# A change to a kernel

A Trainium2 kernel in raw Bass. Each change is traced through the code before it is run; then its result is given, and at the end why.

## The inputs

From the reference program:

~~~python
D_MODEL = 1024
BATCH = 1
SEQ = 1024
DEPTH = 1
DEC_BATCH = 8
DEC_SEQ = 4
PAST_LEN = 1024
PAGE_SIZE = 128
MIX_WIDTH = D_MODEL
ATTN_WIDTH = MIX_WIDTH // 2
CONV_WIDTH = MIX_WIDTH - ATTN_WIDTH
N_HEADS = 4
N_SUB = 2 * N_HEADS
HEAD_DIM = ATTN_WIDTH // N_SUB
CONV_K = 3
ROPE_THETA = 10000.0
Q_BLOCK = 128
PROJ_COLS = 3 * ATTN_WIDTH + 3 * CONV_WIDTH
N_GROUPS = 4
EXP_PER_GROUP = 8
N_EXPERTS = N_GROUPS * EXP_PER_GROUP
TOP_K_EXP = 2
D_EXPERT = D_MODEL // 4
NORM_EPS = 1e-6
SUBLN_EPS = 1e-5
kernel_name = 'hymba_diffattn_shortconv_hmoe_adaln_step'
~~~

The reference program's inputs, by name, type and shape:

~~~text
x_prompt: float32 [1, 1024, 1024]
x_sample: float32 [8, 4, 1024]
cache_k: float32 [1, 80, 128, 8, 64]
cache_v: float32 [1, 80, 128, 4, 128]
state_conv: float32 [1, 8, 2, 512]
page_table: int32 [8, 8]
c_prompt: float32 [1, 1024]
c_sample: float32 [8, 1024]
w_ada: float32 [1, 1024, 6144]
b_ada: float32 [1, 6144]
ln_mix: float32 [1, 1024]
w_in: float32 [1, 1024, 3072]
lam_q1: float32 [1, 64]
lam_k1: float32 [1, 64]
lam_q2: float32 [1, 64]
lam_k2: float32 [1, 64]
subln_g: float32 [1, 128]
w_conv: float32 [1, 3, 512]
w_out: float32 [1, 1024, 1024]
ln_ffn: float32 [1, 1024]
w_router_grp: float32 [1, 1024, 4]
b_router_grp: float32 [1, 4]
w_router_exp: float32 [1, 1024, 32]
b_router_exp: float32 [1, 32]
w_gate: float32 [1, 32, 1024, 256]
w_up: float32 [1, 32, 1024, 256]
w_down: float32 [1, 32, 256, 1024]
ln_final: float32 [1024]
~~~

## The kernel

This version passes the check below. Parts that the changes do not touch are left out, as marked.

~~~python
from contextlib import ExitStack
import concourse.bass as bass
import numpy as np
from concourse import mybir
F32 = mybir.dt.float32
F32R = mybir.dt.float32r
I32 = mybir.dt.int32
ALU = mybir.AluOpType
ACT = mybir.ActivationFunctionType
AX_X = mybir.AxisListType.X
P = 128
D = 1024
DC = D // P
SEQ = 1024
NSEQ, LNEW = 8, 4
NSAMP = NSEQ * LNEW
NT = SEQ // P + 1
TOK = SEQ + NSAMP
AW = 512
HEADS, SUBS, HD = 4, 8, 64
PAGES = 8
NG, EPG = 4, 8
NE = NG * EPG
FE = 256
FC = FE // P
MAXT = 2 * TOK // P + NE
MAXT += MAXT % 2
TCOLS = MAXT + 2
NOROW = 1 << 16
LAM_INIT = 0.2
NORM_EPS, SUBLN_EPS = 1e-6, 1e-5
SCALE = HD ** -0.5
NEG = -1e30
TB = TOK // 3
CUW = 2 + SEQ + NSEQ * (2 + LNEW)
_C = {}
# ... lines 37 to 42 left out
NCONST = _n
def constants():
    c = np.zeros((P, NCONST), np.float32)
    def put(name, v):
        a, b = _C[name]
        c[:v.shape[0], a:b] = v.reshape(v.shape[0], -1)
# ... lines 49 to 75 left out
def build(nc, consts, x_prompt, x_sample, cache_k, cache_v, state_conv, page_table, c_prompt, c_sample,
# ... lines 77 to 97 left out
    down_v = w_down[0].rearrange("e (p c) n -> e p c n", c=FC)
    with ExitStack() as ctx:
        K = 1024
        def at(name, off_bytes, shape, dt=F32):
            return nc.alloc_sbuf_tensor_at(name, shape, dt, offset=BASE + off_bytes)
        BASE = -(-nc.sbuf_base // 64) * 64
        psum = ctx.enter_context(nc.psum_tensor("psum", [P, 8, 512], F32))
        def sem(name):
            return ctx.enter_context(nc.semaphore(name))
        O_AB, O_X, O_W, O_H, O_VKQ, O_MA = 8 * K, 24 * K, 60 * K, 108 * K, 141 * K, 189 * K
# ... lines 108 to 111 left out
        def C(name, rows=P):
            a, b = _C[name]
            return cst[0:rows, a:b]
# ... lines 115 to 118 left out
        WADA = (O_MA, O_MA + 8 * K, O_H + 9 * K, O_H + 17 * K, O_H + 25 * K, O_VKQ + 34 * K)
# ... lines 120 to 170 left out
        otmp = at("otmp", O_H + 31 * K, [P, 512])
        rt = at("rt", O_H, [P, 3300])
        lsel = [at(f"lsel{i}", O_MA + 4 * K + 512 * i, [P, P]) for i in range(4)]
        hsel = [at(f"hsel{i}", O_MA + 6 * K + 256 * i, [P, TCOLS]) for i in range(4)]
        xrow = at("xrow", O_MA, [P, TCOLS], I32)
        yidx = at("yidx", O_MA + 256, [P, TCOLS], I32)
        plan = at("plan", O_MA + 10 * K, [1, TCOLS + 2], I32)
        cw = at("cw", O_MA + 768, [P, 2, NT])
        vmap = at("vmap", O_MA + 8 * K, [P, 3, TCOLS])
        wgu = [at(f"wgu{i}", O_W + 16 * K * i, [P, 2, DC, FE]) for i in range(2)]
        wdn = [at(f"wdn{i}", O_W + 32 * K + 8 * K * i, [P, FC, D]) for i in range(2)]
        wguL = [at(f"wguL{i}", O_W + 16 * K * i, [P, 2, DC, FE]) for i in range(2)]
        wdnL = [at(f"wdnL{i}", O_W + 32 * K + 8 * K * i, [P, FC, D]) for i in range(2)]
        wguH = [at(f"wguH{i}", O_VKQ + 16 * K * i, [P, 2, DC, FE]) for i in range(2)]
        wdnH = [at(f"wdnH{i}", O_VKQ + 32 * K + 8 * K * i, [P, FC, D]) for i in range(2)]
# ... lines 186 to 188 left out
        xgH = [at(f"xgH{i}", O_H + 4 * K * i, [P, DC, P]) for i in range(2)]
        xgL = [at(f"xgL{i}", O_H + 8 * K + 4 * K * i, [P, DC, P]) for i in range(2)]
        th = [at(f"th{i}", O_H + 16 * K + K * i, [P, FE]) for i in range(2)]
        hid = [at(f"hid{i}", O_H + 18 * K + K * i, [P, FE]) for i in range(2)]
        hidH = [at(f"hidH{i}", O_H + 20 * K + K * i, [P, FC, P]) for i in range(2)]
        hidL = [at(f"hidL{i}", O_H + 22 * K + K * i, [P, FC, P]) for i in range(2)]
# ... lines 195 to 211 left out
        R, off = {}, 0
        for name, n in (("ohs", NT * NE), ("oh1", NT * NE), ("oh2", NT * NE), ("el", NT * NE), ("ta", NT * NE), ("tb", NT * NE),
                        ("base", NT * NE), ("gm", NT), ("gs", NT * NG), ("ge", NT * NG), ("gsum", NT), ("gp", NT),
                        ("eq4", NT * NG), ("ohg", NT * NG), ("pen", NT * NG), ("mn", NT), ("m1", NT), ("m2", NT), ("dd", NT), ("ee", NT),
                        ("ws", NT), ("cnt", NE), ("nt", NE), ("inca", NE), ("incb", NE), ("first", NE), ("slot", 2 * NT),
                        ("lo", 2 * NT), ("hi", 2 * NT), ("pcol", 1)):
            R[name] = rt[:, off:off + n]
            off += n
        assert off <= 3300
        MID = TCOLS
        ones = at("ones", O_H + 15 * K, [P, P])
        slot_i = at("slot_i", O_H + 14 * K + 256, [P, 2 * NT], I32)
        slot_lo = at("slot_lo", O_H + 14 * K, [P, 2 * NT], I32)
        slot_hi = at("slot_hi", O_H + 14 * K + 128, [P, 2 * NT], I32)
        names = """const_in cond_in bias_in wada_in0 wada_in1 wada_in2 cond_th cond_act condT_ps condT_sb ada_ps ada_sb gain_done
        mod_out mix_rows_in lam_in lam_exp lam_done wqkv_in x_in0 x_in1 x_in2 ssq_done rstd_done h_done hT_ps hT_sb q_ps k_ps v_ps
# ... lines 228 to 238 left out
        S = {n: sem(n) for n in names}
        block = ctx.enter_context(nc.Block())
        def rows(t):
            return P if t < NT - 1 else NSAMP
        def mixT(c, lo, n):
            return (mixA if c < 4 else mixC)[:, c % 4, lo:lo + n]
        MOD = {"shift_a": 0, "scale_a": 1, "gate_a": 2, "shift_f": 3, "scale_f": 4, "gate_f": 5}
        def load_mod(eng, name, dst_p, dst_s, s):
            a = MOD[name] * D
            eng.dma_start(dst_p[:, :], mod_dram[0, a:a + D].partition_broadcast(P)).then_inc(s, 16)
            for i in range(NSEQ):
                eng.dma_start(dst_s[LNEW * i:LNEW * i + LNEW, :],
                              mod_dram[1 + i, a:a + D].partition_broadcast(LNEW)).then_inc(s, 16)
        ROWSEMS = 16 * (1 + NSEQ)
        def expert_steps(eng, step, mid):
            for b in range(2):
                step(b, b, 0, True, 2)
            with eng.Fori(0, mid) as m:
                for b in range(2):
                    step(2 * m + (2 + b), b, m + 1, False, 2)
            for b in range(2):
                step(2 * mid + (2 + b), b, mid + 1, False, 1 - b)
        def r32(ap):
            return ap.bitcast(F32R)
        W = S
        @block.sync
        def _(sp):
            sp.dma_start(cst[:, :], consts).then_inc(S["const_in"], 16)
            sp.dma_start(cond[0:1, :], c_prompt).then_inc(S["cond_in"], 16)
# ... lines 268 to 308 left out
            def page_of(s, p):
                return sp.value_load(pt_sb[0:1, s * PAGES + p:s * PAGES + p + 1], min_val=0, max_val=kc.shape[0] - 1)
            def load_keys(s):
                for g in range(2):
                    n = 2 * s + g
                    if n >= 3:
                        sp.wait_ge(W["kp_ps"], 4 * (n - 2))
                    for j in range(4):
                        page = page_of(s, 4 * g + j)
                        sp.dma_start(kseq[n % 3][:, j, :], kc[bass.ds(page, 1)].rearrange("o p c -> p (o c)")).then_inc(S[f"kseq_in{n % 3}"], 16)
            def load_values(s):
                if s >= 2:
                    sp.wait_ge(W["do_ps"], s - 1)
                for p in range(PAGES):
                    page = page_of(s, p)
                    sp.dma_start(vseq[s % 2][:, p, :], vc[bass.ds(page, 1)].rearrange("o p c -> p (o c)")).then_inc(S[f"vseq_in{s % 2}"], 16)
                sp.dma_start(vnew[s % 2][:, :], vs_out[LNEW * s:LNEW * s + LNEW, :]).then_inc(S[f"vseq_in{s % 2}"], 16)
            load_keys(0)
# ... lines 327 to 341 left out
            for t in range(NT):
# ... lines 343 to 345 left out
                sp.dma_start(x1[0:rows(t), t, :], src).then_inc(S["sub2_rows_in"], 16)
            def load_gate_up(e, b):
                sp.dma_start(wgu[b][:, 0, :, :], gate_v[bass.ds(e, 1)].rearrange("o p c n -> p (o c) n")).then_inc(S[f"wgate_in{b}"], 16)
                sp.dma_start(wgu[b][:, 1, :, :], up_v[bass.ds(e, 1)].rearrange("o p c n -> p (o c) n")).then_inc(S[f"wup_in{b}"], 16)
            sp.wait_ge(W["x1_done"], 2 * NT)
            load_gate_up(0, 0)
            sp.wait_ge(W["h2_done"], NT)
            load_mod(sp, "gate_f", gate_fp, gate_fs, S["fin_rows_in"])
            sp.dma_start(lnfin[:, :], ln_final.partition_broadcast(P)).then_inc(S["fin_rows_in"], 16)
            sp.wait_ge(W["plan_done"], 1)
            mid = sp.value_load(plan[0:1, MID:MID + 1], min_val=NE // 2 - 2, max_val=MAXT // 2 - 2)
            def load_weights(j, b, i, first, left):
                if left:
                    if not (first and b == 0):
                        sp.wait_ge(W["gu_ps"], j)
                    load_gate_up(sp.value_load(plan[0:1, bass.ds(j + 1, 1)], min_val=0, max_val=NE - 1), 1 - b)
                e = sp.value_load(plan[0:1, bass.ds(j, 1)], min_val=0, max_val=NE - 1)
                if not first:
                    sp.wait_ge(W["y_ps"], j - 1)
                sp.dma_start(wdn[b][:, :, :], down_v[bass.ds(e, 1)].rearrange("o p c n -> p (o c) n")).then_inc(S[f"wdn_in{b}"], 16)
            expert_steps(sp, load_weights, mid)
            for b in range(2):
                sp.wait_ge(W[f"y_out{b}"], 16 * mid + 32)
                sp.sem_inc(S["go_on"], 1)
            def load_pair(t):
                n = rows(t)
                for k in range(2):
                    a = TOK * k + P * t
                    sp.dma_start(yg[t % 3][k][0:n, :], y_dram[a:a + n, :]).then_inc(S[f"yg_in{t % 3}"], 16)
# ... lines 375 to 388 left out
        def bank(b, n=512, rows_=P):
            return psum[0:rows_, b, 0:n]
        def page_scores(pe, s, p):
            n = s * PAGES + p
            pe.wait_ge(W["kp_sb"], n + 1)
            if p == 0 and s >= 2:
                pe.wait_ge(W["dexp_done"], 2 * s - 2)
            for c in range(4):
                last = nc.tensor.matmul(psum[0:32, 2 * (s % 2) + p // 4, P * (p % 4):P * (p % 4) + P], qbd[:, s, c, :], kTp[n % 2][:, c, :],
                                        start=(c == 0), stop=(c == 3))
            last.then_inc(S["dscore_ps"], 1)
        @block.tensor
        def _(pe):
# ... lines 402 to 416 left out
            def x_transposes(t):
                pe.wait_ge(W["h_done"], t + 1)
                if t >= 1:
                    pe.wait_ge(W["hT_sb"], t)
                n = rows(t)
                for c in range(DC):
                    last = tr(psum[:, c // 4, P * (c % 4):P * (c % 4) + n], hrow[t % 2][0:n, P * c:P * c + P], ident[0:n, 0:n])
                last.then_inc(S["hT_ps"], 1)
            def qk_transposes(t):
                n = rows(t)
                for name, src, b in (("q", qrow, 5), ("k", krow, 6)):
                    pe.wait_ge(W[f"{name}_done"], t + 1)
                    if t >= 1:
                        pe.wait_ge(W[f"{name}T_sb"], t)
                    for h in range(HEADS):
                        last = tr(psum[:, b, P * h:P * h + n], src[t % 2][0:n, P * h:P * h + P], ident[0:n, 0:n])
                    last.then_inc(S[f"{name}T_ps"], 1)
# ... lines 434 to 450 left out
            def state_transposes():
                pe.wait_ge(W["state_in"], 32)
                pe.wait_ge(W["qT_sb"], NT)
                pe.wait_ge(W["kT_sb"], NT)
                for i in range(4):
                    tr(psum[:, 6, 16 * i:16 * i + 16], state_sb[:, P * i:P * i + P], ident[0:16, 0:16])
                    last = tr(psum[:, 6, 64 + 4 * i:64 + 4 * i + 3], wconv_sb[:, P * i:P * i + P], ident[0:3, 0:3])
                last.then_inc(S["state_ps"], 1)
                pe.wait_ge(W["v_done"], NT)
                pe.wait_ge(W["k_done"], NT)
# ... lines 461 to 487 left out
            def weighted_values(w):
                i, h = divmod(w, HEADS)
                pe.wait_ge(W["adT_sb"], w + 1)
                if h == 0 and i >= 2:
                    pe.wait_ge(W["attT_sb"], i - 1)
                for kt in range(i + 1):
                    last = mm(psum[:, 6 + i % 2, P * h:P * h + P], adT[:, kt, :], v_sb[:, kt, P * h:P * h + P], start=(kt == 0), stop=(kt == i))
                last.then_inc(S["o_ps"], 1)
            def att_transposes(i):
                pe.wait_ge(W["att_done"], i + 1)
                for h in range(HEADS):
                    last = tr(psum[:, 6 + i % 2, P * h:P * h + P], attrow[:, P * h:P * h + P], ident)
                last.then_inc(S["attT_ps"], 1)
# ... lines 501 to 572 left out
            def router(t):
                n = rows(t)
                pe.wait_ge(W["h2_done"], t + 1)
                if t >= 1:
                    pe.wait_ge(W["h2T_sb"], t)
                for c in range(DC):
                    last = tr(psum[:, 4 + c // 4, P * (c % 4):P * (c % 4) + n], h2row[t % 2][0:n, P * c:P * c + P], ident[0:n, 0:n])
                last.then_inc(S["h2T_ps"], 1)
            def logits_of(t):
                n = rows(t)
                pe.wait_ge(W["h2T_sb"], t + 1)
                if t >= 1:
                    pe.wait_ge(W["lg_done"], t)
                for c in range(DC):
                    last = mm(psum[0:n, 6, 0:NG + NE], h2T[t % 2][:, c, 0:n], wrt[:, c, :], start=(c == 0), stop=(c == DC - 1))
                last.then_inc(S["lg_ps"], 1)
# ... lines 589 to 608 left out
            mm(psum[:, 0, 0:NT * NE], C("upper"), ohs, start=True, stop=True)
            mm(psum[:, 1, 0:NT * NE], ones[:, :], ohs, start=True, stop=True).then_inc(S["cnt_ps"], 1)
            pe.wait_ge(W["tcols_done"], 1)
            tr(psum[0:1, 7, 0:P], R["pcol"], ident).then_inc(S["plan_ps"], 1)
# ... lines 613 to 617 left out
            mid = pe.value_load(plan[0:1, MID:MID + 1], min_val=NE // 2 - 2, max_val=MAXT // 2 - 2)
            def three_passes(out, xH, xL, wH, wL, chunks):
                parts = ((xH, wH), (xH, wL), (xL, wH))
                for c in range(chunks):
                    for k, (x, w) in enumerate(parts):
                        ins = mm(out, r32(x(c)), r32(w(c)), start=(c == 0 and k == 0), stop=(c == chunks - 1 and k == 2))
                return ins
            def gather_transposes(b):
                for c in range(DC):
                    last = tr(psum[:, c // 4, P * (c % 4):P * (c % 4) + P], xg[b][:, c:D:DC], ident)
                last.then_inc(S["xgT_ps"], 1)
            def down_products(j, b, i):
                pe.wait_ge(W["hidL_done"], j + 1)
                pe.wait_ge(W["wdnL_done"], j + 1)
                for n in range(2):
                    a = slice(512 * n, 512 * n + 512)
                    last = three_passes(psum[:, 5 + n, :], lambda c: hidH[b][:, c, :], lambda c: hidL[b][:, c, :],
                                        lambda c: wdnH[b][:, c, a], lambda c: wdnL[b][:, c, a], FC)
                last.then_inc(S["y_ps"], 1)
            def expert_products(j, b, i, first, left):
                pe.wait_ge(W["xgL_done"], j + 1)
                pe.wait_ge(W["wguL_done"], 2 * j + 2)
                three_passes(psum[:, 2 + b, :].rearrange("p (g n) -> p g n", g=2), lambda c: xgH[b][:, c, :], lambda c: xgL[b][:, c, :],
                             lambda c: wguH[b][:, :, c, :], lambda c: wguL[b][:, :, c, :], DC).then_inc(S["gu_ps"], 1)
                if left:
                    pe.wait_ge(W[f"xg_in{1 - b}"], 16 * (i + 1 + b))
                    gather_transposes(1 - b)
                if not (first and b == 0):
                    if not (first and b == 1):
                        pe.wait_ge(W["y_done"], j - 1)
                    down_products(j - 1, 1 - b, i)
                pe.wait_ge(W["hid_done"], j + 1)
                for c in range(FC):
                    last = tr(psum[:, 4, P * c:P * c + P], hid[b][:, c:FE:FC], ident)
                last.then_inc(S["hidT_ps"], 1)
            pe.wait_ge(W["xg_in0"], 16)
            gather_transposes(0)
            expert_steps(pe, expert_products, mid)
            pe.wait_ge(W["y_done"], 2 * mid + 3)
            down_products(2 * mid + 3, 1, mid + 1)
        def bc(ap, shape, axes):
            for a in axes:
                ap = ap.unsqueeze(a)
            return ap.to_broadcast(shape)
        @block.scalar
        def _(act):
            A = nc.scalar.activation
            steps = [0]
            def link(ins):
                steps[0] += 1
                ins.then_inc(S["act_step"], 1)
                act.wait_ge(S["act_step"], steps[0])
# ... lines 670 to 673 left out
            def squares(t):
                n = rows(t)
                act.wait_ge(W[f"x_in{t % 3}"], 16 * (t // 3 + 1))
                if t >= 1:
                    act.wait_ge(W["ssq_done"], t)
                A(junk[0:n, :], xin[t % 3][0:n, :], ACT.Square, accum_out=ssq[0:n, t:t + 1]).then_inc(S["ssq_done"], 1)
            def copy_hT(t):
                n = rows(t)
                act.wait_ge(W["hT_ps"], t + 1)
                nc.scalar.copy(hT[:, :, P * t:P * t + n], psum[:, 0:2, :].rearrange("p b (c n) -> p (b c) n", c=4)[:, :, 0:n]).then_inc(S["hT_sb"], 1)
            act.wait_ge(W["mod_out"], 16)
            load_mod(act, "shift_a", shift_p, shift_s, S["mix_rows_in"])
# ... lines 686 to 689 left out
            for t in range(NT):
# ... lines 691 to 698 left out
                dst = v_sb[:, t, :] if t < NT - 1 else vs_row[0:n, :]
                nc.scalar.copy(dst, psum[0:n, 4, :]).then_inc(S["v_done"], 1)
                for u in ([t - 1] if t >= 1 else []) + ([t] if t == NT - 1 else []):
                    m = rows(u)
                    for name, dst, dst_s, b in (("q", qT, qTs, 5), ("k", kT, kTs, 6)):
                        act.wait_ge(W[f"{name}T_ps"], u + 1)
                        to = dst[:, :, P * u:P * u + P] if u < NT - 1 else dst_s[:, :, :]
                        nc.scalar.mul(to, psum[:, b, :].rearrange("p (h n) -> p h n", h=HEADS)[:, :, 0:m],
                                      SCALE if name == "q" else 1.0).then_inc(S[f"{name}T_sb"], 1)
            for i in range(4):
                for tb in range(3):
                    n = 3 * i + tb
                    act.wait_ge(W["cv_ps"], n + 1)
                    if n >= 1:
                        act.wait_ge(W["cu_done"], n)
                    nc.scalar.copy(cg_sb[:, :], psum[:, 3 * (n % 2) + 1, 0:TB]).then_inc(S["cg_sb_s"], 1)
                    if tb == 0 and i >= 1:
                        act.wait_ge(W["conv_done"], 2 * i)
                    nc.scalar.copy(bg_sb[:, TB * tb:TB * tb + TB], psum[:, 3 * (n % 2), 0:TB]).then_inc(S["bg_sb_s"], 1)
            pe2 = [pexp, pexp2]
            def exps(w, u):
                nk = P * (w // HEADS + 1)
                act.wait_ge(W["nmax_done"], 2 * w + u + 1)
                if w >= 2:
                    act.wait_ge(W["adiff_done"], w - 1)
                src = psum[:, 2 * u:2 * u + 2, :].rearrange("p b n -> p (b n)")[:, 0:nk]
                k = 2 * (w % 2) + u
                A(pe2[w % 2][:, u, 0:nk], src, ACT.Exp, bias=nm[:, k:k + 1], accum_out=ls[:, k:k + 1]).then_inc(S["exp_done"], 1)
            def head_squares(i):
                act.wait_ge(W["o_ps"], 4 * i + 4)
                if i >= 1:
                    act.wait_ge(W["att_done"], i)
                for h in range(HEADS):
                    if h or i:
                        act.wait_ge(W["ssqh_done"], 4 * i + h)
                    A(ajunk[:, 0:P], psum[:, 6 + i % 2, P * h:P * h + P], ACT.Square, scale=r1s[i % 2][:, h:h + 1],
                      accum_out=hss[:, h:h + 1]).then_inc(S["ssqh_done"], 1)
            def copy_attT(i):
                act.wait_ge(W["attT_ps"], i + 1)
                nc.scalar.copy(mixA[:, :, P * i:P * i + P], psum[:, 6 + i % 2, :].rearrange("p (h n) -> p h n", h=HEADS)).then_inc(S["attT_sb"], 1)
            act.wait_ge(W["cv_ps"], 12)
            exps(0, 0)
            exps(0, 1)
            for w in range(8 * HEADS):
# ... lines 743 to 745 left out
                act.wait_ge(W["adT_ps"], w + 1)
                nc.scalar.copy(adT[:, 0:i + 1, :], psum[:, 4:6, :].rearrange("p b (c n) -> p (b c) n", c=4)[:, 0:i + 1, :]).then_inc(S["adT_sb"], 1)
                if w + 1 < 8 * HEADS:
                    exps(w + 1, 1)
                if w == 2:
                    act.wait_ge(W["nc_ps"], 1)
                    nc.scalar.copy(nc_row[:, :], psum[0:18, 7, :]).then_inc(S["nc_sb"], 1)
                if h == 1 and i >= 1:
                    head_squares(i - 1)
# ... lines 755 to 758 left out
            for s in range(NSEQ):
                for p in range(PAGES):
                    n = s * PAGES + p
                    act.wait_ge(W["kp_ps"], n + 1)
                    if n >= 2:
                        act.wait_ge(W["dscore_ps"], n - 1)
                    nc.scalar.copy(kTp[n % 2][:, :, :], psum[:, 4 + n % 2, :].rearrange("p (c n) -> p c n", c=4)).then_inc(S["kp_sb"], 1)
                act.wait_ge(W["dmax_done"], s + 1)
                if s >= 2:
# ... lines 768 to 773 left out
            for h in range(HEADS):
                nc.scalar.copy(orow[:, h, :], psum[32 * h:32 * h + 32, 6, P * h:P * h + P]).then_inc(S["oT_sb"], 1)
            act.wait_ge(W["oT_sb"], 4)
            for h in range(HEADS):
# ... lines 778 to 780 left out
            act.wait_ge(W["attsT_ps"], 1)
            nc.scalar.copy(mixA[:, :, SEQ:TOK], psum[:, 5, 0:HEADS * NSAMP].rearrange("p (h n) -> p h n", h=HEADS)).then_inc(S["attsT_sb"], 1)
            def copy_h2T(t):
                n = rows(t)
                act.wait_ge(W["h2T_ps"], t + 1)
                if t >= 2:
                    act.wait_ge(W["lg_ps"], t - 1)
                nc.scalar.copy(h2T[t % 2][:, :, 0:n], psum[:, 4:6, :].rearrange("p b (c n) -> p (b c) n", c=4)[:, :, 0:n]).then_inc(S["h2T_sb"], 1)
            for t in range(NT):
                n = rows(t)
                if t >= 1:
                    copy_h2T(t - 1)
                act.wait_ge(W["x1_done"], 2 * t + 2)
                if t >= 1:
                    act.wait_ge(W["ssq2_done"], t)
                A(ojunk[0:n, :], x1[0:n, t, :], ACT.Square, accum_out=ss2[0:n, t:t + 1]).then_inc(S["ssq2_done"], 1)
            copy_h2T(NT - 1)
            def lead_gate_up(j, b, i):
                for g in range(2):
                    act.wait_ge(W[f"{('wgate', 'wup')[g]}_in{b}"], 16 * i + 16)
                    nc.scalar.copy(r32(wguH[b][:, g, :, :]), wgu[b][:, g, :, :]).then_inc(S["wguH_done"], 1)
            lead_gate_up(0, 0, 0)
            act.wait_ge(W["rexp_in"], 1)
            A(R["ge"], R["gs"], ACT.Exp).then_inc(S["rexp_done"], 1)
            act.wait_ge(W["rexp_in"], 2)
            A(R["ee"], R["dd"], ACT.Exp).then_inc(S["rexp_done"], 1)
            act.wait_ge(W["plan_done"], 1)
            mid = act.value_load(plan[0:1, MID:MID + 1], min_val=NE // 2 - 2, max_val=MAXT // 2 - 2)
            def lead_rows(b):
                nc.scalar.copy(r32(xgH[b][:, :, :]), psum[:, 0:2, :].rearrange("p b (c n) -> p (b c) n", c=4)).then_inc(S["xgH_done"], 1)
            def copy_y(j, b, i, stored):
                act.wait_ge(W["y_ps"], j + 1)
                if stored:
                    act.wait_ge(W[f"y_out{b}"], 16 * i)
                nc.scalar.copy(yrow[b][:, :], psum[:, 5:7, :].rearrange("p b n -> p (b n)")).then_inc(S["y_done"], 1)
            def expert_copies(j, b, i, first, left):
                if left:
                    lead_gate_up(j + 1, 1 - b, i + b)
                act.wait_ge(W["gu_ps"], j + 1)
                A(th[b][:, :], psum[:, 2 + b, 0:FE], ACT.Tanh, scale=0.5).then_inc(S["th_done"], 1)
                if left:
                    act.wait_ge(W["xgT_ps"], j + 2)
                    lead_rows(1 - b)
                act.wait_ge(W[f"wdn_in{b}"], 16 * i + 16)
                nc.scalar.copy(r32(wdnH[b][:, :, :]), wdn[b][:, :, :]).then_inc(S["wdnH_done"], 1)
                if not (first and b == 0):
                    copy_y(j - 1, 1 - b, i - 1 + b, not first)
                act.wait_ge(W["hidT_ps"], j + 1)
                nc.scalar.copy(r32(hidH[b][:, :, :]), psum[:, 4, 0:FE].rearrange("p (c n) -> p c n", c=FC)).then_inc(S["hidH_done"], 1)
            act.wait_ge(W["xgT_ps"], 1)
            lead_rows(0)
            expert_steps(act, expert_copies, mid)
            copy_y(2 * mid + 3, 1, mid + 1, True)
            def scaled(t):
                n = rows(t)
                act.wait_ge(W[f"yg_in{t % 3}"], 32 * (t // 3 + 1))
                y0 = yg[t % 3][0][0:n, :]
                nc.scalar.mul(y0, y0, cw[0:n, 0, t:t + 1]).then_inc(S["scaled_done"], 1)
# ... lines 839 to 848 left out
        def _(dve):
            TT, TS, STT = nc.vector.tensor_tensor, nc.vector.tensor_scalar, nc.vector.scalar_tensor_tensor
            RED = nc.vector.tensor_reduce
            steps = [0]
            def link(ins):
                steps[0] += 1
                ins.then_inc(S["dve_step"], 1)
                dve.wait_ge(S["dve_step"], steps[0])
# ... lines 857 to 880 left out
            def mod_row(t, which):
                return (which[0] if t < NT - 1 else which[1])[0:rows(t), :]
            def make_h(t):
                n = rows(t)
                dve.wait_ge(W["rstd_done"], t + 1)
                if t >= 2:
                    dve.wait_ge(W["hT_ps"], t - 1)
                h = hrow[t % 2][0:n, :]
                link(STT(h, xin[t % 3][0:n, :], rstd[0:n, t:t + 1], mod_row(t, (scale_p, scale_s)), ALU.mult, ALU.mult))
                TT(h, h, mod_row(t, (shift_p, shift_s)), ALU.add).then_inc(S["h_done"], 1)
# ... lines 891 to 949 left out
            def maxima(w, u):
                i = w // HEADS
                dve.wait_ge(W["s_ps"], 2 * w + u + 1)
                diag = scores[:, u, P * i:P * i + P]
                TT(diag, diag, C("mask"), ALU.add).then_inc(S["mask_done"], 1)
                dve.wait_ge(W["mask_done"], 2 * w + u + 1)
                k = 2 * (w % 2) + u
                RED(nm[:, k:k + 1], scores[:, u, 0:P * (i + 1)], AX_X, ALU.max, negate=True).then_inc(S["nmax_done"], 1)
            def attention_rows(i):
                dve.wait_ge(W["rstdh_done"], i + 1)
                if i >= 1:
                    dve.wait_ge(W["attT_ps"], i)
                link(TT(hsc, r1s[i % 2], hrs, ALU.mult))
                for h in range(HEADS):
                    last = STT(attrow[:, P * h:P * h + P], psum[:, 6 + i % 2, P * h:P * h + P], hsc[:, h:h + 1], gsub, ALU.mult, ALU.mult)
                last.then_inc(S["att_done"], 1)
# ... lines 966 to 999 left out
            def sample_maxima(s):
                b = s % 2
                dve.wait_ge(W["ds_ps"], s + 1)
                TT(snew[b][:, :], psum[0:32, 7, 256:256 + LNEW], C("dmask", 32), ALU.add).then_inc(S["dnew_done"], 1)
                dve.wait_ge(W["dnew_done"], s + 1)
                RED(dmx[:, 0:1], psum[0:32, 2 * b:2 * b + 2, :].rearrange("p b n -> p (b n)"), AX_X, ALU.max)
                link(RED(dmx[:, 1:2], snew[b][:, :], AX_X, ALU.max))
                link(TT(dmx[:, 2:3], dmx[:, 0:1], dmx[:, 1:2], ALU.max))
                TS(dmx[:, 3 + b:4 + b], dmx[:, 2:3], -1.0, None, ALU.mult).then_inc(S["dmax_done"], 1)
            def sample_weights(s):
                b = s % 2
                dve.wait_ge(W["da_ps"], s + 1)
                seq = [aTs[b][:, :, :].rearrange("p n (h x) -> p n h x", h=HEADS)[:, :, :, LNEW * r:LNEW * r + LNEW] for r in (s - 2, s)] if s >= 2 else [
                    None, aTs[b][:, :, :].rearrange("p n (h x) -> p n h x", h=HEADS)[:, :, :, LNEW * s:LNEW * s + LNEW]]
                if s >= 2:
                    dve.wait_ge(W["do_ps"], s - 1)
                    nc.vector.memset(seq[0], 0.0)
                nc.vector.tensor_copy(seq[1][:, 0:PAGES], psum[:, 7, 0:16 * PAGES].rearrange("p (n h q) -> p n h q", n=PAGES, h=HEADS))
                nc.vector.tensor_copy(seq[1][0:LNEW, PAGES], psum[0:LNEW, 7, 16 * PAGES:16 * PAGES + 16].rearrange("p (h q) -> p h q", h=HEADS)).then_inc(S["da_sb"], 1)
            def sample_pairs(s):
                dve.wait_ge(W["dexp_done"], 2 * s + 2)
                link(TT(dl[:, 2:3], dl[:, 0:1], dl[:, 1:2], ALU.add))
                link(nc.vector.reciprocal(dr[:, 0:1], dl[:, 2:3]))
                link(TT(dr[:, 1:2], dr[:, 0:1], sgn, ALU.mult))
                TS(pairs[s % 2][:, :], C("pair", 32), dr[:, 1:2], None, ALU.mult).then_inc(S["pair_done"], 1)
# ... lines 1025 to 1038 left out
            def make_h2(t):
                n = rows(t)
                dve.wait_ge(W["rstd2_done"], t + 1)
                if t >= 2:
                    dve.wait_ge(W["h2T_ps"], t - 1)
                    dve.wait_ge(W[f"h2_out{t % 2}"], 16 * (t // 2))
                h = h2row[t % 2][0:n, :]
                link(STT(h, x1[0:n, t, :], rs2[0:n, t:t + 1], mod_row(t, (scale_p, scale_s)), ALU.mult, ALU.mult))
                TT(h, h, mod_row(t, (shift_p, shift_s)), ALU.add).then_inc(S["h2_done"], 1)
            def take_logits(t):
                n = rows(t)
                dve.wait_ge(W["lg_ps"], t + 1)
                TT(logit[0:n, t, :], psum[0:n, 6, 0:NG + NE], brt[0:n, :], ALU.add).then_inc(S["lg_done"], 1)
# ... lines 1052 to 1077 left out
            LG, LE = logit[:, :, 0:NG], logit[:, :, NG:NG + NE]
            iota4, iota32 = C("iota")[:, 0:NG], C("iota")[:, 0:NE]
            def first_max(eq, oh, scores_, top, k, iota, mn):
                link(RED(top, scores_, AX_X, ALU.max))
                link(TT(eq, scores_, bc(top, [P, NT, k], (2,)), ALU.is_equal))
                link(STT(eq, eq, -64.0, bc(iota, [P, NT, k], (1,)), ALU.mult, ALU.add))
                link(RED(mn, eq, AX_X, ALU.min))
                link(TT(oh, eq, bc(mn, [P, NT, k], (2,)), ALU.is_equal))
            first_max(r3("eq4", NG), r3("ohg", NG), LG, R["gm"], NG, iota4, R["mn"])
            TT(r3("gs", NG), LG, bc(R["gm"], [P, NT, NG], (2,)), ALU.subtract).then_inc(S["rexp_in"], 1)
            link(TS(R["pen"], R["ohg"], -NEG, NEG, ALU.mult, ALU.add))
            el4 = R["el"].rearrange("p (t g e) -> p t g e", g=NG, e=EPG)
# ... lines 1090 to 1092 left out
            first_max(r3("ta", NE), r3("oh2", NE), r3("el", NE), R["m2"], NE, iota32, R["mn"])
            TT(R["dd"], R["m2"], R["m1"], ALU.subtract).then_inc(S["rexp_in"], 1)
            for k in ("oh1", "oh2"):
                link(TT(r3(k, NE), r3(k, NE), bc(C("valid"), [P, NT, NE], (2,)), ALU.mult))
# ... lines 1097 to 1123 left out
            pcol = R["pcol"]
            link(RED(pcol, R["ta"][:, 0:NE], AX_X, ALU.add))
            TS(pcol, pcol, float(NE - 1), None, ALU.min).then_inc(S["tcols_done"], 1)
            link(TS(R["mn"][0:1, 0:1], inc[0:1, NE - 1:NE], -3.0, None, ALU.add))
            link(nc.vector.tensor_copy(plan[0:1, MID + 1:MID + 2], R["mn"][0:1, 0:1]))
            link(TS(plan[0:1, MID:MID + 1], plan[0:1, MID + 1:MID + 2], 1, None, ALU.logical_shift_right))
            dve.wait_ge(W["plan_ps"], 1)
            nc.vector.tensor_copy(plan[0:1, 0:TCOLS], psum[0:1, 7, 0:TCOLS]).then_inc(S["plan_done"], 1)
            link(TT(base, psum[:, 0, 0:NT * NE].rearrange("p (t e) -> p t e", e=NE), base, ALU.add))
            link(STT(base, bc(R["first"], [P, NT, NE], (1,)), float(P), base, ALU.mult, ALU.add))
            slot = R["slot"].rearrange("p (t k) -> p t k", k=2)
            for k, name in enumerate(("oh1", "oh2")):
                link(TT(r3("ta", NE), r3(name, NE), base, ALU.mult))
                link(RED(slot[:, :, k], r3("ta", NE), AX_X, ALU.add))
            link(nc.vector.tensor_copy(slot_i[:, :], R["slot"]))
# ... lines 1139 to 1151 left out
            link(TS(vmap[:, 1, :], psum[:, 2, 0:TCOLS], TOK + 0.5, float(-TOK), ALU.is_gt, ALU.mult))
            link(STT(vmap[:, 0, :], psum[:, 2, 0:TCOLS], -1.0, vmap[:, 0, :], ALU.add, ALU.add))
            link(TT(vmap[:, 1, :], vmap[:, 1, :], vmap[:, 0, :], ALU.add))
            link(nc.vector.tensor_copy(xrow[:, :], vmap[:, 1, :]))
            nc.vector.tensor_copy(yidx[:, :], vmap[:, 0, :]).then_inc(S["plan_done"], 1)
            mid = dve.value_load(plan[0:1, MID:MID + 1], min_val=NE // 2 - 2, max_val=MAXT // 2 - 2)
            def rest_gate_up(j, b, g):
                dve.wait_ge(W["wguH_done"], 2 * j + g + 1)
                TT(r32(wguL[b][:, g, :, :]), wgu[b][:, g, :, :], wguH[b][:, g, :, :], ALU.subtract).then_inc(S["wguL_done"], 1)
            def rest_rows(j, b):
                dve.wait_ge(W["xgH_done"], j + 1)
                TT(r32(xgL[b][:, :, :]), psum[:, 0:2, :].rearrange("p b (c n) -> p (b c) n", c=4), xgH[b][:, :, :],
                   ALU.subtract).then_inc(S["xgL_done"], 1)
            def expert_rests(j, b, i, first, left):
                if left:
                    rest_gate_up(j + 1, 1 - b, 0)
                dve.wait_ge(W["th_done"], j + 1)
                STT(gated[b][:, :], th[b][:, :], 1.0, psum[:, 2 + b, 0:FE], ALU.add, ALU.mult).then_inc(S["m_dve_step"], 1)
                dve.wait_ge(S["m_dve_step"], j + 1)
                STT(hid[b][:, :], gated[b][:, :], 0.5, psum[:, 2 + b, FE:2 * FE], ALU.mult, ALU.mult).then_inc(S["hid_done"], 1)
                if left:
                    rest_gate_up(j + 1, 1 - b, 1)
                    rest_rows(j + 1, 1 - b)
                dve.wait_ge(W["wdnH_done"], j + 1)
                TT(r32(wdnL[b][:, :, :]), wdn[b][:, :, :], wdnH[b][:, :, :], ALU.subtract).then_inc(S["wdnL_done"], 1)
                dve.wait_ge(W["hidH_done"], j + 1)
                TT(r32(hidL[b][:, :, :]), psum[:, 4, 0:FE].rearrange("p (c n) -> p c n", c=FC), hidH[b][:, :, :],
                   ALU.subtract).then_inc(S["hidL_done"], 1)
            for g in range(2):
                rest_gate_up(0, 0, g)
            rest_rows(0, 0)
            expert_steps(dve, expert_rests, mid)
            def finish(t):
                n = rows(t)
                dve.wait_ge(W["rstd3_done"], t + 1)
                if t >= 2:
                    dve.wait_ge(W[f"fin_out{t % 2}"], 16 * (t // 2))
                STT(fin[t % 2][0:n, :], x1[0:n, t, :], rs2[0:n, t:t + 1], lnfin[0:n, :], ALU.mult, ALU.mult).then_inc(S["fin_done"], 1)
# ... lines 1190 to 1201 left out
        def _(pool):
            steps = [0]
            def link(ins):
                steps[0] += 1
                ins.then_inc(S["pool_step"], 1)
                pool.wait_ge(S["pool_step"], steps[0])
            def inverse_root(dst, src, width, eps, done):
                link(nc.gpsimd.tensor_scalar(src, src, 1.0 / width, eps, ALU.mult, ALU.add))
                n, m = src.shape
                nc.gpsimd.tensor_tensor(dst, src, C("half", n).to_broadcast([n, m]), ALU.pow).then_inc(done, 1)
            def store_mod(a, b, blocks, gains):
                pool.wait_ge(W["ada_sb"], blocks)
                pool.wait_ge(W["gain_done"], gains)
                pool.dma_start(mod_dram[:, a:b], mod[:, a:b]).then_inc(S["mod_out"], 16)
            store_mod(0, 2 * D, 4, 1)
            def root(t):
                n = rows(t)
                pool.wait_ge(W["ssq_done"], t + 1)
                inverse_root(rstd[0:n, t:t + 1], ssq[0:n, t:t + 1], D, NORM_EPS, S["rstd_done"])
# ... lines 1221 to 1223 left out
            for t in range(NT):
# ... lines 1225 to 1230 left out
                pool.dma_start(ko, krow[t % 2][0:n, :]).then_inc(S[f"kv_out{t % 2}"], 16)
                pool.dma_start(vo, v_sb[:, t, :] if t < NT - 1 else vs_row[0:n, :]).then_inc(S[f"kv_out{t % 2}"], 16)
            def pad_queries(i):
                if i >= 2:
                    pool.wait_ge(W["s_ps"], 8 * (i - 1))
                link(nc.gpsimd.tensor_copy(qz[i % 2][0:64, 0, :, :], qT[0:64, :, P * i:P * i + P]))
                nc.gpsimd.tensor_copy(qz[i % 2][64:P, 1, :, :], qT[64:P, :, P * i:P * i + P]).then_inc(S["qz_done"], 1)
                pool.wait_ge(W["qz_done"], i + 1)
# ... lines 1239 to 1268 left out
            def gather_rows(j, b):
                nc.gpsimd.tensor_copy(gidx[b][:, :], xrow[:, bass.ds(j, 1)]).then_inc(S["gidx_done"], 1)
                pool.wait_ge(W["gidx_done"], j + 1)
                pool.sem_inc(S["go_on"], 1)
                nc.gpsimd.indirect_dma_start(xg[b][:, :], None, h2_dram, bass.IndirectOffsetOnAxis(ap=gidx[b][:, 0:1], axis=0),
                                             bounds_check=TOK - 1, oob_is_err=False).then_inc(S[f"xg_in{b}"], 16)
            def scatter_rows(j, b):
                pool.wait_ge(W["y_done"], j + 1)
                pool.sem_inc(S["go_on"], 1)
                nc.gpsimd.tensor_copy(sidx[b][:, :], yidx[:, bass.ds(j, 1)]).then_inc(S["sidx_done"], 1)
                pool.wait_ge(W["sidx_done"], j + 1)
                pool.sem_inc(S["go_on"], 1)
                nc.gpsimd.indirect_dma_start(y_dram, bass.IndirectOffsetOnAxis(ap=sidx[b][:, 0:1], axis=0), yrow[b][:, :], None,
                                             bounds_check=2 * TOK - 1, oob_is_err=False).then_inc(S[f"y_out{b}"], 16)
            def move_rows(j, b, i, first, left):
                if left == 2:
                    pool.wait_ge(W["xgT_ps"], j + 1)
                    pool.sem_inc(S["go_on"], 1)
                    gather_rows(j + 2, b)
                if not (first and b == 0):
                    scatter_rows(j - 1, 1 - b)
# ... lines 1290 to 1297 left out
_INS = ['x_prompt', 'x_sample', 'cache_k', 'cache_v', 'state_conv', 'page_table', 'c_prompt', 'c_sample',
        'w_ada', 'b_ada', 'ln_mix', 'w_in', 'lam_q1', 'lam_k1', 'lam_q2', 'lam_k2', 'subln_g', 'w_conv', 'w_out',
        'ln_ffn', 'w_router_grp', 'b_router_grp', 'w_router_exp', 'b_router_exp', 'w_gate', 'w_up', 'w_down', 'ln_final']
_OUTS = [(1, SEQ, D), (NSEQ, LNEW, D), (1, 1, SEQ, SUBS, HD), (1, 1, SEQ, HEADS, 2 * HD), (1, 1, 2, AW),
         (1, NSEQ, LNEW, SUBS, HD), (1, NSEQ, LNEW, HEADS, 2 * HD), (1, NSEQ, 2, AW)]
def kernel(**inputs):
# ... lines 1304 to 1307 left out
    args.append(nc.dram_tensor("in_consts_dram", [P, NCONST], F32, kind="ExternalInput").ap())
    for name in _INS:
        a = np.ascontiguousarray(inputs[name])
        arrays[f"in_{name}_dram"] = a
        args.append(nc.dram_tensor(f"in_{name}_dram", a.shape, mybir.dt.from_np(a.dtype), kind="ExternalInput").ap())
    for i, shape in enumerate(_OUTS):
        args.append(nc.dram_tensor(f"out_{i}_dram", shape, F32, kind="ExternalOutput").ap())
    args.append(nc.dram_tensor("mod_scratch", [NSEQ + 1, 6 * D], F32, kind="Internal").ap())
    args.append(nc.dram_tensor("h2_scratch", [TOK, D], F32, kind="Internal").ap())
    args.append(nc.dram_tensor("y_scratch", [2 * TOK, D], F32, kind="Internal").ap())
# ... lines 1318 to 1321 left out
~~~

## The check

Each version is built for the chip and then run in the instruction-level simulator with its race detector on. The run must end, and the outputs must be finite and agree with the reference within bounds. A version can fail by a data race, a semaphore race, a deadlock, NaN or inf, wrong values, a read of memory that it has not written, or a refusal by the build. The simulator fills memory that was never written with NaN and refuses most reads of bytes that still belong to an earlier tile. The race detector takes semaphore waits and drains, with what follows from them, as order. Queue order serves between TensorE's matmuls and transposes, except in the row-tile case below; on another engine it does not order a compute instruction's write after an earlier compute instruction's read, whatever the distance. It also counts as data races, when nothing orders them, two engines on one PSUM bank and 32-partition quadrant, reads included; two matmuls from different row tiles of one tiling mode into one bank and quadrant; and two Pool instructions in which different Q7 cores both read or both write the same 16 partitions, the cores being counted from each operand's start partition. A wait on an engine's compute instruction covers its earlier compute instructions. Most reads of SBUF or PSUM bytes last written under another tensor's name are refused, padding included.

## Change 1, to the kernel above

~~~diff
--- before.py
+++ after.py
@@ -174,7 +174,7 @@
         hsel = [at(f"hsel{i}", O_MA + 6 * K + 256 * i, [P, TCOLS]) for i in range(4)]
         xrow = at("xrow", O_MA, [P, TCOLS], I32)
         yidx = at("yidx", O_MA + 256, [P, TCOLS], I32)
-        plan = at("plan", O_MA + 10 * K, [1, TCOLS + 2], I32)
+        plan = at("plan", O_MA + 10 * K, [1, TCOLS + NE + 2], I32)
         cw = at("cw", O_MA + 768, [P, 2, NT])
         vmap = at("vmap", O_MA + 8 * K, [P, 3, TCOLS])
         wgu = [at(f"wgu{i}", O_W + 16 * K * i, [P, 2, DC, FE]) for i in range(2)]
@@ -218,7 +218,7 @@
             R[name] = rt[:, off:off + n]
             off += n
         assert off <= 3300
-        MID = TCOLS
+        INC, MID = TCOLS, TCOLS + NE
         ones = at("ones", O_H + 15 * K, [P, P])
         slot_i = at("slot_i", O_H + 14 * K + 256, [P, 2 * NT], I32)
         slot_lo = at("slot_lo", O_H + 14 * K, [P, 2 * NT], I32)
@@ -258,6 +258,15 @@
                     step(2 * m + (2 + b), b, m + 1, False, 2)
             for b in range(2):
                 step(2 * mid + (2 + b), b, mid + 1, False, 1 - b)
+        def expert_of(eng, j):
+            return eng.value_load(plan[0:1, bass.ds(j, 1)], min_val=0, max_val=NE - 1)
+        def step_of(e, before):
+            return (e - before + NE) & 1
+        def in_slot(eng, e, body, new=1):
+            for slot in range(2):
+                bit = (e + (1 - slot)) & 1
+                with eng.Fori(0, (bit + new) >> 1):
+                    body(slot)
         def r32(ap):
             return ap.bitcast(F32R)
         W = S
@@ -352,18 +361,23 @@
             sp.wait_ge(W["h2_done"], NT)
             load_mod(sp, "gate_f", gate_fp, gate_fs, S["fin_rows_in"])
             sp.dma_start(lnfin[:, :], ln_final.partition_broadcast(P)).then_inc(S["fin_rows_in"], 16)
+            def load_expert(e, b, i, first, last):
+                if not (first and b == 0) and not last:
+                    sp.wait_ge(W["gu_ps"], sp.value_load(plan[0:1, bass.ds(e + (INC - 1), 1)], min_val=1, max_val=MAXT))
+                if not last:
+                    load_gate_up(e + 1, 1 - b)
+                if not first:
+                    sp.wait_ge(W["y_ps"], sp.value_load(plan[0:1, bass.ds(e + (INC - 2), 1)], min_val=1, max_val=MAXT))
+                sp.dma_start(wdn[b][:, :, :], down_v[bass.ds(e, 1)].rearrange("o p c n -> p (o c) n")).then_inc(S[f"wdn_in{b}"], 16)
+            load_expert(0, 0, 0, True, False)
             sp.wait_ge(W["plan_done"], 1)
             mid = sp.value_load(plan[0:1, MID:MID + 1], min_val=NE // 2 - 2, max_val=MAXT // 2 - 2)
-            def load_weights(j, b, i, first, left):
-                if left:
-                    if not (first and b == 0):
-                        sp.wait_ge(W["gu_ps"], j)
-                    load_gate_up(sp.value_load(plan[0:1, bass.ds(j + 1, 1)], min_val=0, max_val=NE - 1), 1 - b)
-                e = sp.value_load(plan[0:1, bass.ds(j, 1)], min_val=0, max_val=NE - 1)
-                if not first:
-                    sp.wait_ge(W["y_ps"], j - 1)
-                sp.dma_start(wdn[b][:, :, :], down_v[bass.ds(e, 1)].rearrange("o p c n -> p (o c) n")).then_inc(S[f"wdn_in{b}"], 16)
-            expert_steps(sp, load_weights, mid)
+            load_expert(1, 1, 0, True, False)
+            with sp.Fori(0, NE // 2 - 2) as m:
+                for b in range(2):
+                    load_expert(2 * m + (2 + b), b, m + 1, False, False)
+            for b in range(2):
+                load_expert(NE - 2 + b, b, NE // 2 - 1, False, b == 1)
             for b in range(2):
                 sp.wait_ge(W[f"y_out{b}"], 16 * mid + 32)
                 sp.sem_inc(S["go_on"], 1)
@@ -627,18 +641,24 @@
                     last = tr(psum[:, c // 4, P * (c % 4):P * (c % 4) + P], xg[b][:, c:D:DC], ident)
                 last.then_inc(S["xgT_ps"], 1)
             def down_products(j, b, i):
+                e = expert_of(pe, j)
                 pe.wait_ge(W["hidL_done"], j + 1)
-                pe.wait_ge(W["wdnL_done"], j + 1)
-                for n in range(2):
-                    a = slice(512 * n, 512 * n + 512)
-                    last = three_passes(psum[:, 5 + n, :], lambda c: hidH[b][:, c, :], lambda c: hidL[b][:, c, :],
-                                        lambda c: wdnH[b][:, c, a], lambda c: wdnL[b][:, c, a], FC)
-                last.then_inc(S["y_ps"], 1)
+                pe.wait_ge(W["wdnL_done"], e + 1)
+                def products(slot):
+                    for n in range(2):
+                        a = slice(512 * n, 512 * n + 512)
+                        last = three_passes(psum[:, 5 + n, :], lambda c: hidH[b][:, c, :], lambda c: hidL[b][:, c, :],
+                                            lambda c: wdnH[slot][:, c, a], lambda c: wdnL[slot][:, c, a], FC)
+                    last.then_inc(S["y_ps"], 1)
+                in_slot(pe, e, products)
             def expert_products(j, b, i, first, left):
+                e = expert_of(pe, j)
                 pe.wait_ge(W["xgL_done"], j + 1)
-                pe.wait_ge(W["wguL_done"], 2 * j + 2)
-                three_passes(psum[:, 2 + b, :].rearrange("p (g n) -> p g n", g=2), lambda c: xgH[b][:, c, :], lambda c: xgL[b][:, c, :],
-                             lambda c: wguH[b][:, :, c, :], lambda c: wguL[b][:, :, c, :], DC).then_inc(S["gu_ps"], 1)
+                pe.wait_ge(W["wguL_done"], 2 * e + 2)
+                out = psum[:, 2 + b, :].rearrange("p (g n) -> p g n", g=2)
+                in_slot(pe, e, lambda slot: three_passes(out, lambda c: xgH[b][:, c, :], lambda c: xgL[b][:, c, :],
+                                                         lambda c: wguH[slot][:, :, c, :], lambda c: wguL[slot][:, :, c, :],
+                                                         DC).then_inc(S["gu_ps"], 1))
                 if left:
                     pe.wait_ge(W[f"xg_in{1 - b}"], 16 * (i + 1 + b))
                     gather_transposes(1 - b)
@@ -795,11 +815,14 @@
                     act.wait_ge(W["ssq2_done"], t)
                 A(ojunk[0:n, :], x1[0:n, t, :], ACT.Square, accum_out=ss2[0:n, t:t + 1]).then_inc(S["ssq2_done"], 1)
             copy_h2T(NT - 1)
-            def lead_gate_up(j, b, i):
+            def lead_gate_up(slot, i):
                 for g in range(2):
-                    act.wait_ge(W[f"{('wgate', 'wup')[g]}_in{b}"], 16 * i + 16)
-                    nc.scalar.copy(r32(wguH[b][:, g, :, :]), wgu[b][:, g, :, :]).then_inc(S["wguH_done"], 1)
-            lead_gate_up(0, 0, 0)
+                    act.wait_ge(W[f"{('wgate', 'wup')[g]}_in{slot}"], 16 * i + 16)
+                    nc.scalar.copy(r32(wguH[slot][:, g, :, :]), wgu[slot][:, g, :, :]).then_inc(S["wguH_done"], 1)
+            def lead_down(slot, i):
+                act.wait_ge(W[f"wdn_in{slot}"], 16 * i + 16)
+                nc.scalar.copy(r32(wdnH[slot][:, :, :]), wdn[slot][:, :, :]).then_inc(S["wdnH_done"], 1)
+            lead_gate_up(0, 0)
             act.wait_ge(W["rexp_in"], 1)
             A(R["ge"], R["gs"], ACT.Exp).then_inc(S["rexp_done"], 1)
             act.wait_ge(W["rexp_in"], 2)
@@ -815,14 +838,18 @@
                 nc.scalar.copy(yrow[b][:, :], psum[:, 5:7, :].rearrange("p b n -> p (b n)")).then_inc(S["y_done"], 1)
             def expert_copies(j, b, i, first, left):
                 if left:
-                    lead_gate_up(j + 1, 1 - b, i + b)
+                    e = expert_of(act, j + 1)
+                    in_slot(act, e, lambda slot: lead_gate_up(slot, e >> 1), step_of(e, expert_of(act, j)))
                 act.wait_ge(W["gu_ps"], j + 1)
                 A(th[b][:, :], psum[:, 2 + b, 0:FE], ACT.Tanh, scale=0.5).then_inc(S["th_done"], 1)
                 if left:
                     act.wait_ge(W["xgT_ps"], j + 2)
                     lead_rows(1 - b)
-                act.wait_ge(W[f"wdn_in{b}"], 16 * i + 16)
-                nc.scalar.copy(r32(wdnH[b][:, :, :]), wdn[b][:, :, :]).then_inc(S["wdnH_done"], 1)
+                if first and b == 0:
+                    lead_down(0, 0)
+                else:
+                    e = expert_of(act, j)
+                    in_slot(act, e, lambda slot: lead_down(slot, e >> 1), step_of(e, expert_of(act, j - 1)))
                 if not (first and b == 0):
                     copy_y(j - 1, 1 - b, i - 1 + b, not first)
                 act.wait_ge(W["hidT_ps"], j + 1)
@@ -1127,6 +1154,7 @@
             link(TS(R["mn"][0:1, 0:1], inc[0:1, NE - 1:NE], -3.0, None, ALU.add))
             link(nc.vector.tensor_copy(plan[0:1, MID + 1:MID + 2], R["mn"][0:1, 0:1]))
             link(TS(plan[0:1, MID:MID + 1], plan[0:1, MID + 1:MID + 2], 1, None, ALU.logical_shift_right))
+            nc.vector.tensor_copy(plan[0:1, INC:INC + NE], inc[0:1, :])
             dve.wait_ge(W["plan_ps"], 1)
             nc.vector.tensor_copy(plan[0:1, 0:TCOLS], psum[0:1, 7, 0:TCOLS]).then_inc(S["plan_done"], 1)
             link(TT(base, psum[:, 0, 0:NT * NE].rearrange("p (t e) -> p t e", e=NE), base, ALU.add))
@@ -1155,25 +1183,33 @@
             link(nc.vector.tensor_copy(xrow[:, :], vmap[:, 1, :]))
             nc.vector.tensor_copy(yidx[:, :], vmap[:, 0, :]).then_inc(S["plan_done"], 1)
             mid = dve.value_load(plan[0:1, MID:MID + 1], min_val=NE // 2 - 2, max_val=MAXT // 2 - 2)
-            def rest_gate_up(j, b, g):
-                dve.wait_ge(W["wguH_done"], 2 * j + g + 1)
-                TT(r32(wguL[b][:, g, :, :]), wgu[b][:, g, :, :], wguH[b][:, g, :, :], ALU.subtract).then_inc(S["wguL_done"], 1)
+            def rest_gate_up(e, slot, g):
+                dve.wait_ge(W["wguH_done"], 2 * e + (g + 1))
+                TT(r32(wguL[slot][:, g, :, :]), wgu[slot][:, g, :, :], wguH[slot][:, g, :, :], ALU.subtract).then_inc(S["wguL_done"], 1)
+            def rest_down(e, slot):
+                dve.wait_ge(W["wdnH_done"], e + 1)
+                TT(r32(wdnL[slot][:, :, :]), wdn[slot][:, :, :], wdnH[slot][:, :, :], ALU.subtract).then_inc(S["wdnL_done"], 1)
             def rest_rows(j, b):
                 dve.wait_ge(W["xgH_done"], j + 1)
                 TT(r32(xgL[b][:, :, :]), psum[:, 0:2, :].rearrange("p b (c n) -> p (b c) n", c=4), xgH[b][:, :, :],
                    ALU.subtract).then_inc(S["xgL_done"], 1)
             def expert_rests(j, b, i, first, left):
                 if left:
-                    rest_gate_up(j + 1, 1 - b, 0)
+                    e = expert_of(dve, j + 1)
+                    new = step_of(e, expert_of(dve, j))
+                    in_slot(dve, e, lambda slot: rest_gate_up(e, slot, 0), new)
                 dve.wait_ge(W["th_done"], j + 1)
                 STT(gated[b][:, :], th[b][:, :], 1.0, psum[:, 2 + b, 0:FE], ALU.add, ALU.mult).then_inc(S["m_dve_step"], 1)
                 dve.wait_ge(S["m_dve_step"], j + 1)
                 STT(hid[b][:, :], gated[b][:, :], 0.5, psum[:, 2 + b, FE:2 * FE], ALU.mult, ALU.mult).then_inc(S["hid_done"], 1)
                 if left:
-                    rest_gate_up(j + 1, 1 - b, 1)
+                    in_slot(dve, e, lambda slot: rest_gate_up(e, slot, 1), new)
                     rest_rows(j + 1, 1 - b)
-                dve.wait_ge(W["wdnH_done"], j + 1)
-                TT(r32(wdnL[b][:, :, :]), wdn[b][:, :, :], wdnH[b][:, :, :], ALU.subtract).then_inc(S["wdnL_done"], 1)
+                if first and b == 0:
+                    rest_down(0, 0)
+                else:
+                    e = expert_of(dve, j)
+                    in_slot(dve, e, lambda slot: rest_down(e, slot), step_of(e, expert_of(dve, j - 1)))
                 dve.wait_ge(W["hidH_done"], j + 1)
                 TT(r32(hidL[b][:, :, :]), psum[:, 4, 0:FE].rearrange("p (c n) -> p c n", c=FC), hidH[b][:, :, :],
                    ALU.subtract).then_inc(S["hidL_done"], 1)
~~~

### Trace

1. The diff in order.
- `plan` grows from `[1, TCOLS+2]` to `[1, TCOLS+NE+2]`. `INC` is new and `MID` moves.
- New helpers: `expert_of`, `step_of`, `in_slot` (a 0-or-1-trip `Fori` per weight slot).
- SP: a loop over 32 experts replaces the loop over row tiles. It touches `wgu`, `wdn`, `wgate_in`, `wup_in`, `wdn_in`, and waits on `gu_ps` and `y_ps`.
- PE: the weight slot is chosen by expert parity, and the waits on `wguL_done` and `wdnL_done` count experts.
- ACT: `lead_gate_up` and `lead_down` run only for a new expert.
- DVE: one added copy of `inc` into `plan`, and `rest_gate_up`/`rest_down` run only for a new expert.

2. Sizes. `MAXT = 2112 // 128 + 32 = 48`, so `TCOLS = 50`, `INC = 50`, `MID = 82`. The last index used is `MID + 1 = 83`, and `plan` has 84 columns. It takes 336 bytes instead of 208, at `O_MA + 10K`. Printed neighbours: `vmap` ends at 8K + 600, `hsel` by 7K, `lsel` at 6K. None reaches 10K. Some tensors are placed in lines left out, so a neighbour there cannot be excluded from the print.

3. The plan's contents. `inc[NE-1]` is the total T, because `(T - 3) >> 1` gives `mid` and the steps number `2*mid + 4`. T = 32 gives mid 14 and 32 steps; T = 33 gives mid 15 and 34 steps. The floor `NE // 2 - 2` agrees with one tile at least per expert, though the line computing `nt` is left out. `pcol` is clamped to 31, so a padding tile repeats expert 31. The expert sequence then starts at 0 and rises by 0 or 1 per tile.

4. Question: is the added copy ordered? `tensor_copy(plan[0:1, INC:INC + NE], inc[0:1, :])` has no increment. The next DVE instruction is the copy that increments `plan_done`, and a wait on it covers earlier DVE instructions. SP first reads `INC` columns in `load_expert(1, ...)`, after `wait_ge(W["plan_done"], 1)`. ACT waits on `plan_done` too. DVE's own reads of `plan` come after several `link` calls, whose waits cover the copy. PE's wait stands in left-out lines, before its existing `value_load`. `inc` is fp32 and `plan` int32, the same conversion as the neighbouring copy into `MID + 1`. The columns written by the two neighbours are disjoint. The later overwrite of `rt` bytes by `xgL` on DVE follows those same links. Closed.

5. Helper arithmetic. For e = 4: slot 0 has bit `(4+1)&1 = 1`, slot 1 has `4&1 = 0`. With `new = 1` the trips are 1 and 0. With `new = 0` they are `(1+0)>>1 = 0` and 0. For e = 5 slot 1 runs. `step_of(5, 4) = 33 & 1 = 1`; `step_of(5, 5) = 32 & 1 = 0`. The helpers rely on a `Fori` that skips its body at zero trips. The passing loop never had fewer than 14 trips, and the Trainium skill does not say how zero is treated; the verdict does not rest on this.

6. SP loop. e = 0: no wait, gate/up of expert 1 into slot 1, down of 0 into slot 0. e = 1: wait `gu_ps >= inc[0]`, load expert 2 into slot 0, then down of 1 into slot 1. Middle, m = 6, b = 0: e = 14, wait `plan[INC + 13] = inc[13]`, load 15 into slot 1, wait `y_ps >= inc[12]`, down 14 into slot 0. The last loop trip reaches e = 29 and loads 30. The tail: e = 30 loads 31; e = 31 has `last` true and only loads its down weights. Every expert is loaded once, and the index e + 1 never exceeds 31.

7. Question: can a load overwrite weights in use? Loading e + 1 reuses the slot of e - 1. `gu_ps >= inc[e-1]` means all gate/up products of experts up to e - 1 have finished. Before those, PE waited for `wguL_done >= 2*(e-1) + 2`, so ACT's and DVE's reads of `wgu` had ended. Down weights of e reuse the slot of e - 2, guarded by `y_ps >= inc[e-2]`. The new writes of `wguH`, `wguL`, `wdnH` and `wdnL` follow the DMA wait, so they inherit that order. Closed for the loop.

8. Counts. Expert e is load number `e >> 1` of its slot, and ACT waits for `16*(e >> 1) + 16`. For e = 5 that is 48: experts 1, 3, 5. `wguH_done` rises by 2 per expert, and DVE waits for `2*e + g + 1`. `wdnH_done` and `wdnL_done` rise by 1 per expert, and the waits are `e + 1`. Two loads on one DMA semaphore are never in flight together, by step 7, so the DMA-semaphore hazard the Trainium skill's DMA page warns of is absent.

9. Question: can the engines block one another? Take inc[0] = 3. Tiles 0 to 2 use expert 0; SP waits for `gu_ps >= 3`. At step 2 ACT leads expert 1's gate/up, which was loaded before that wait. PE makes product 2, SP loads expert 2 and then down 1, and ACT needs down 1 only at step 3. In general, at first tile j of e, SP needs `gu_ps >= j` and `y_ps >= inc[e-2] <= j - 1`. Both come from PE steps up to j - 1, which need ACT and DVE work only of steps up to j - 1, and Pool's row gathers, whose own waits are on earlier steps. With one tile per expert this reduces to the old waits `j` and `j - 1`. No cycle.

10. Question: did a skipped wait order something else? `xgL[1-b]` is written after `xgH_done >= j + 2`, which follows PE's transposes, in turn after products j - 1. Bank `2 + b` is rewritten only after `xgL_done >= j + 1`, which comes after DVE's reads of tile j - 2. `th`, `gated` and `hid` follow `gu_ps` through the same chain. Banks 5 and 6 keep `y_done`. None went through the skipped waits.

11. Names. `wguL` shares bytes with `wgu`. A repeated tile only rereads `wguL` and `wguH`; DVE rereads `wgu` only after a new DMA wrote it under that name. The same holds for `wdnL`.

12. Earlier loads. `wgu[1]` (`O_W + 16K`) and `wdn[0]` (`O_W + 32K`) are now filled after `x1_done >= 18` and `h2_done >= 9`, before `plan_done`. That is earlier than before. Whether `h2row`, `h2T` or router weights lie in those bytes is decided in left-out lines 120 to 170. Readers before `x1_done` and `make_h2`'s own row operands are covered. A data race here is possible, not shown.

13. Weighing. Counts, slots and order agree on the printed lines. The riskiest printed access is the reload of a weight slot, closed by `sp.wait_ge(W["gu_ps"], ...)` on `inc[e-1]`. What remains is unseen placement for the early loads, then the longer `plan`. The forecast is a pass.

Verdict before the run: it passes the check (chance of passing: 74 in 100).

### Result

The version failed with a data race.

~~~text
RaceCondition: Single-core race (core 0)
READ(wgu0_155) without proper synchronization with prior op WRITE(wguL0_159) which is DVE instruction #757, but this READ is only synchronized with DVE instructions through #756.
Prior Instruction I-9492 : DVE TensorTensor wait:S[wguH_done]>=1 out=[dt.float32r@wguL0_159_set:[[4096, 128], [1, 2048]]] in=[dt.float32@wgu0_155_set:[[4096, 128], [1, 2048]], dt.float32@wguH0_163_set:[[4096, 128], [1, 2048]]] op=AluOpType.subtract  update:S[wguL_done]++1
Current Instruction I-7096 : ACT TensorCopy wait:S[wgate_in0]>=R[Activation_tmp_7093] out=[dt.float32r@wguH0_163_set:[[4096, 128], [1, 2048]]] in=[dt.float32@wgu0_155_set:[[4096, 128], [1, 2048]]]  update:S[wguH_done]++1
~~~

## Trying a fix

The prior write, DVE #757 with `wguH_done` >= 1, is `rest_gate_up(0, 0, 0)`. The ACT read of `wgu0` waits on a register count, so it stands in `in_slot`'s slot 0. ACT's `xgT_ps` >= 1 likely carries order through #756, via left-out gather lines; its next `gu_ps` >= 1 would cover #757 through `wguL_done` >= 2. The read is therefore in step 0. There `before` is 0 and `e` is 0 or 1: for 1, slot 0's bit is 0; for 0, `new` is 0. Both give zero trips, yet the body ran. Likely `Fori` enters its body untested, which step 5 left open. The line at fault is `with eng.Fori(0, (bit + new) >> 1):`. A repair must skip the body by a real branch; one in the helper mends PE, ACT and DVE together.

~~~diff
--- before.py
+++ after.py
@@ -265,6 +265,6 @@
         def in_slot(eng, e, body, new=1):
             for slot in range(2):
-                bit = (e + (1 - slot)) & 1
-                with eng.Fori(0, (bit + new) >> 1):
+                off = (e + slot) & 1
+                with eng.If((off + 1) - new < 1):
                     body(slot)
         def r32(ap):
~~~

A matching slot gives `off` 0, and with `new` 1 the tested value is 0, so the body runs. Every other case gives 1 or 2 and is skipped, so step 0 no longer rereads `wgu0` and the semaphore counts stay per expert. The main risk is the branch form: no printed line uses `If` on an engine, and its condition must accept this expression. A hidden fault in the early loads is also possible, so the odds are moderate. Chance of passing: 57 in 100.

The patched version passed the check.

The pass bears out the cause: the patch only replaces `Fori` by `If` in `in_slot`, with a test that selects the same cases as the old count, and the race is gone. It cures the fault, adds no wait and gives up no part of the change. The engine `If` accepted the condition. The route of order through #756 remains a guess at left-out gather lines. The printed loops with at least 14 trips need no mending. The patched version was not run on a chip.

## Why change 1 failed

The rule follows from the message, the printed code and the run: a `Fori` whose count comes out as zero at run time still runs its body. Before the change `lead_gate_up` had no such loop around it; each call waited for a fresh load of its slot. A program that executes an unused body would be harmed on a chip too: `wguH0` could be rebuilt from remainders and `wguH_done` miscounted (not run).

The trace in hindsight. Step 5 went wrong. It noted that the helpers rely "on a `Fori` that skips its body at zero trips", and then closed with "the verdict does not rest on this". It did: step 8's "`wguH_done` rises by 2 per expert" and step 11's "DVE rereads `wgu` only after a new DMA" hold only if unused slots are skipped. Step 7's "they inherit that order" fails too: an unused body passes its DMA wait on an old count, and on TensorE it would raise `gu_ps` again, so `gu_ps >= inc[e-1]` would no longer mean that those products have finished.

The check available was to run ACT's step 0 with both bodies executing. The slot 0 body waits for a count already reached, and it stands before `act.wait_ge(W["gu_ps"], j + 1)`, so no wait covers DVE's in-place write. That exposes the race at the first step. Step 13 was false for the same reason: it named the reload of a weight slot as the riskiest printed access and said "What remains is unseen placement for the early loads, then the longer `plan`", dropping the zero-trip question.

The early-load race left open in step 12 is not this failure; the patched version keeps those loads and met no race in the simulator.

To carry over. When the count of a `Fori` can come out as zero at run time, trace the zero case with the body executed once, unless a zero-trip skip is established: a semaphore threshold already reached does not hold the body back.
